# A change to a kernel

A Trainium2 kernel in Tile. Each change is traced through the code before it is run; then its result is given, and at the end why.

## The inputs

From the reference program:

~~~python
D_MODEL = 2048
BATCH = 1
SEQ = 256
DEPTH = 2
CONV_CH = D_MODEL // 2
CONV_WIDTH = 31
NSA_HEADS = 16
NSA_HEAD_DIM = 64
NSA_KV_GROUPS = 4
NSA_HPG = NSA_HEADS // NSA_KV_GROUPS
NSA_Q = NSA_HEADS * NSA_HEAD_DIM
NSA_KV = NSA_KV_GROUPS * NSA_HEAD_DIM
CMP_STRIDE = 16
CMP_BLOCK = 2 * CMP_STRIDE
CMP_HIDDEN = 256
SLC_BLOCK = 64
SLC_TOPK = 16
WINDOW = 512
Q_BLOCK = 128
FORCE_SCORE = 1.0e3
MIX_WIDTH = CONV_CH + NSA_Q
EVEN_SPLITS = (2 * CONV_CH, NSA_Q, NSA_KV, NSA_KV, NSA_KV, NSA_KV, NSA_KV, NSA_KV, 3 * NSA_HEADS)
EVEN_IN = 2 * CONV_CH + NSA_Q + 6 * NSA_KV + 3 * NSA_HEADS
HG_HEADS = 16
HG_DK = 128
HG_DV = D_MODEL // HG_HEADS
HG_CHUNK = 64
ODD_SPLITS = (HG_HEADS * HG_DK, HG_HEADS * HG_DK, HG_HEADS * HG_DV, HG_HEADS * HG_DV)
ODD_IN = 2 * HG_HEADS * HG_DK + 2 * HG_HEADS * HG_DV
FFN_HIDDEN = ((8 * D_MODEL // 3 + 255) // 256) * 256
N_EVEN = (DEPTH + 1) // 2
N_ODD = DEPTH // 2
EPS = 1e-6
TINY = 1e-30
_drawn_inputs = setup_inputs
def setup_inputs(seed: int = 0) -> dict:
    key = jax.random.key(seed)
    ks = jax.random.split(key, 20)
    dh = NSA_HEAD_DIM
    def nrm(k, shape, scale):
        return jax.random.normal(k, shape, jnp.float32) * scale
    return {
        "x": nrm(ks[0], (BATCH, SEQ, D_MODEL), 1.0),
        "norm_w": 1.0 + nrm(ks[1], (DEPTH, 2, D_MODEL), 0.02),
        "final_norm_w": 1.0 + nrm(ks[2], (D_MODEL,), 0.02),
        "ev_w_in": nrm(ks[3], (N_EVEN, D_MODEL, EVEN_IN), D_MODEL ** -0.5),
        "ev_conv_w": nrm(ks[4], (N_EVEN, CONV_WIDTH, 1, CONV_CH), CONV_WIDTH ** -0.5),
        "ev_conv_b": nrm(ks[5], (N_EVEN, CONV_CH), 0.02),
        "ev_conv_ln_w": 1.0 + nrm(ks[6], (N_EVEN, CONV_CH), 0.02),
        "ev_conv_ln_b": nrm(ks[7], (N_EVEN, CONV_CH), 0.02),
        "ev_cmp_pos": nrm(ks[8], (N_EVEN, 2, CMP_BLOCK, dh), 0.1),
        "ev_cmp_w1": nrm(ks[9], (N_EVEN, 2, CMP_BLOCK * dh, CMP_HIDDEN), (CMP_BLOCK * dh) ** -0.5),
        "ev_cmp_b1": nrm(ks[10], (N_EVEN, 2, CMP_HIDDEN), 0.02),
        "ev_cmp_w2": nrm(ks[11], (N_EVEN, 2, CMP_HIDDEN, dh), CMP_HIDDEN ** -0.5),
        "ev_cmp_b2": nrm(ks[12], (N_EVEN, 2, dh), 0.02),
        "ev_w_out": nrm(ks[13], (N_EVEN, MIX_WIDTH, D_MODEL), MIX_WIDTH ** -0.5),
        "od_w_in": nrm(ks[14], (N_ODD, D_MODEL, ODD_IN), D_MODEL ** -0.5),
        "od_lb_gamma": nrm(ks[15], (DEPTH, HG_HEADS * HG_DK), 0.5),
        "od_gnorm_w": 1.0 + nrm(ks[16], (N_ODD, HG_HEADS * HG_DV), 0.02),
        "od_w_out": nrm(ks[17], (N_ODD, HG_HEADS * HG_DV, D_MODEL), (HG_HEADS * HG_DV) ** -0.5),
        "ffn_w_gu": nrm(ks[18], (DEPTH, D_MODEL, 2 * FFN_HIDDEN), D_MODEL ** -0.5),
        "ffn_w_down": nrm(ks[19], (DEPTH, FFN_HIDDEN, D_MODEL), FFN_HIDDEN ** -0.5),
    }
def setup_inputs(seed=0):
    import zlib
    import numpy as np
    out = dict(_drawn_inputs(seed))
    spreads = {}
    factors = {'final_norm_w': 2.765,
     'ev_conv_ln_w': 3.846,
     'ev_conv_ln_b': 4.551,
     'ev_cmp_b1': 8.0,
     'ev_cmp_b2': 5.024,
     'od_gnorm_w': 6.31}
    for name, (base, spread) in spreads.items():
        noise = np.random.default_rng([zlib.crc32(name.encode()), seed]).standard_normal(out[name].shape)
        drawn = base * np.exp(spread * noise) if base else spread * noise
        out[name] = __import__('jax').numpy.asarray(drawn.astype(out[name].dtype))
    for name, factor in factors.items():
        out[name] = (out[name] * factor).astype(out[name].dtype)
    return out
~~~

## The kernel

This version passes the check below. Parts that the changes do not touch are left out, as marked.

~~~python
from contextlib import ExitStack
import numpy as np
import concourse.bacc as bacc
import concourse.bass as bass
import concourse.tile as tile
from concourse import mybir
from concourse.bass_utils import run_bass_kernel_spmd
F32 = mybir.dt.float32
F32R = mybir.dt.float32r
I32 = mybir.dt.int32
U8 = mybir.dt.uint8
AF = mybir.ActivationFunctionType
ALU = mybir.AluOpType
AX = mybir.AxisListType
S = 256
# ... lines 16 to 32 left out
    ("gamma", 32),
    ("b2k", 1),
    ("pos", 32),
    ("convw", 248),
    ("b2v", 64),
    ("qscale", 8),
    ("slope", 16),
    ("w2k", 256),
    ("w2v", 128),
    ("T0", 128),
    ("T1", 256),
    ("Tc", 32),
    ("cmask", 32),
    ("hmask", 400),
)
def _offsets(cols):
    out, at = {}, 0
    for name, n in cols:
        out[name] = (at, n)
        at += n
    return out, at
OFF_A, NA = _offsets(COLS_A)
OFF_B, NB = _offsets(COLS_B)
class Net:
    def __init__(self, ctx, tc, a):
        self.ctx, self.tc, self.nc, self.a = ctx, tc, tc.nc, a
        pool = lambda name, bufs=1, **kw: ctx.enter_context(tc.tile_pool(name=name, bufs=bufs, **kw))
        self.fix = pool("fix")
# ... lines 61 to 72 stand in the diff
        return f"{base}_{self.n}"
    def tile(self, pool, shape, tag, dtype=F32, bufs=None):
        return pool.tile(shape, dtype, tag=tag, name=self.nm(tag), bufs=bufs)
    def t256(self, tag, bufs=None):
        return self.tile(self.tp, [128, S], tag, bufs=bufs)
    def mx(self):
        return self.tile(self.ps_mx, [128, 512], "mx")
    def ca(self, name):
        o, n = OFF_A[name]
        return self.cst_a[:, o : o + n]
    def cb(self, name):
        o, n = OFF_B[name]
        return self.cst_b[:, o : o + n]
    def rest(self):
        pass
    def in_order(self):
        self.traced = len(self.nc.cur_bb.bb.instructions)
        self.newest = None
    def keep(self):
        new = self.nc.cur_bb.bb.instructions[self.traced :]
        self.traced += len(new)
        for ins in new:
            if ins.engine != mybir.EngineType.PE:
                continue
            if self.newest is not None:
                info = mybir.DependencyInfo(mybir.DependencyClass.NoSync, mybir.DependencyReason.DATA)
                self.tc.add_manual_dep(ins, self.newest, info, reason="in order")
            self.newest = ins.name
    def quarter(self, tag, shape=(128, 4, 2, S), dtype=F32R):
        return self.tile(self.act, list(shape), tag, dtype, bufs=1)
# ... lines 103 to 107 left out
            nc.vector.tensor_sub(lo, src, hi.bitcast(F32))
        else:
            nc.scalar.activation(hi, src, AF.Copy, scale=scale)
            nc.vector.scalar_tensor_tensor(lo, src, scale, hi.bitcast(F32), op0=ALU.mult, op1=ALU.subtract)
    def rsqrt(self, y, v, tag):
        nc = self.nc
        shape = list(v.shape)
        nc.vector.tensor_scalar(y.bitcast(I32), v.bitcast(I32), -0.5, 1597463007.0, op0=ALU.mult, op1=ALU.add)
        for _ in range(3):
            q = self.tile(self.tp, shape, tag + "q", bufs=2)
            nc.vector.tensor_mul(q, y, y)
            nc.vector.scalar_tensor_tensor(q, q, -0.5, v, op0=ALU.mult, op1=ALU.mult)
            nc.vector.scalar_tensor_tensor(y, q, 1.5, y, op0=ALU.add, op1=ALU.mult)
    def inv_rms(self, sums, n):
        nc = self.nc
        v = self.tile(self.tp, [128, 2], "rs_v", bufs=2)
        nc.vector.tensor_scalar(v, sums, 1.0 / n, EPS, op0=ALU.mult, op1=ALU.add)
        tok = self.tile(self.tp, [128, 2], "rs_tok", bufs=2)
        self.rsqrt(tok, v, "rs")
        diag = self.t256("rs_diag", bufs=1)
        for tb in range(2):
            nc.vector.tensor_scalar(
                diag[:, tb * 128 : tb * 128 + 128], self.ca("ident"), tok[:, tb : tb + 1], None, op0=ALU.mult
            )
        pb = self.mx()
        nc.tensor.matmul(pb[:, :S], self.ones, diag, start=True, stop=True)
        bc = self.t256("rs_bc", bufs=2)
        nc.scalar.copy(bc, pb[:, :S])
# ... lines 136 to 152 stand in the diff
                    hi = self.tile(self.wp, [128, 1024], "whi", F32R)
                    lo = self.tile(self.wp, [128, 1024], "wlo", F32R)
                m = nu * ncols
                rs = raw[:, u * ncols : u * ncols + m]
                self.lo_count += 1
                eng = nc.gpsimd if self.lo_pool[self.lo_count % len(self.lo_pool)] else nc.vector
                with self.tc.high_priority(offset=300):
                    nc.scalar.activation(hi[:, :m], rs, AF.Copy)
                    eng.tensor_sub(lo[:, :m], rs, hi[:, :m].bitcast(F32))
                hv = hi[:, :m].rearrange("p (k n) -> p k n", k=nu)
                lv = lo[:, :m].rearrange("p (k n) -> p k n", k=nu)
                yield k + u, nu, hv, lv
                u += nu
            k += nr
    def w_job(self, w, nkt, src, evac, joint=False, ncols=256):
        nc = self.nc
        widths = [min(128, ncols - c) for c in range(0, ncols, 128)]
        ps = [self.tile(self.ps_acc, [128, 512], "acc") for _ in widths]
        for k0, nu, hi, lo in self.units(w, nkt, ncols):
            last = k0 + nu == nkt
            for nt, m in enumerate(widths):
                c = slice(nt * 128, nt * 128 + m)
                o = ps[nt][:m]
                for i in range(nu):
                    k = k0 + i
                    a = src(k)
                    both = a.rearrange("p h t -> p (h t)")
                    h, l = hi[:, i, c], lo[:, i, c]
                    first, end = k == 0, k == nkt - 1
                    if joint:
                        nc.tensor.matmul(o[:, :S], h, a[:, 0, :], start=first, stop=False)
                        nc.tensor.matmul(o[:, :S], h, a[:, 1, :], start=False, stop=False)
                        nc.tensor.matmul(o[:, :S], l, a[:, 0, :], start=False, stop=end)
                    elif end:
                        nc.tensor.matmul(o[:, S:], l, a[:, 0, :], start=False, stop=False)
                        nc.tensor.matmul(o, h, both, start=first, stop=True)
                    else:
                        nc.tensor.matmul(o, h, both, start=first, stop=False)
                        nc.tensor.matmul(o[:, S:], l, a[:, 0, :], start=False, stop=False)
                if last:
                    with self.tc.high_priority(offset=600):
                        evac(nt, ps[nt])
                if joint and nt + 1 < len(widths):
                    yield
            yield
    def x_job(self, w, nkt, ncols, src, evac):
        nc = self.nc
        ps = [self.tile(self.ps_acc, [128, 512], "acc") for _ in range(2)]
        for k0, nu, hi, lo in self.units(w, nkt, ncols):
            last = k0 + nu == nkt
            for tb in range(2):
                t = slice(tb * 128, tb * 128 + 128)
                for i in range(nu):
                    k = k0 + i
                    o = ps[tb][:, :ncols]
                    nc.tensor.matmul(o, src(k)[:, 0, t], hi[:, i, :], start=(k == 0), stop=False)
                    nc.tensor.matmul(o, src(k)[:, 0, t], lo[:, i, :], start=False, stop=False)
                    nc.tensor.matmul(o, src(k)[:, 1, t], hi[:, i, :], start=False, stop=(k == nkt - 1))
                if last:
                    with self.tc.high_priority(offset=600):
                        evac(tb, ps[tb])
            yield
    def half_job(self, w, nkt, ncols, src, evac, keep):
        nc = self.nc
        have = []
        for tb in range(2):
            o = self.tile(self.ps_acc, [128, 512], "acc")[:, :ncols]
            t = slice(tb * 128, tb * 128 + 128)
            for k0, nu, hi, lo in have if tb else self.units(w, nkt, ncols, keep):
                if tb == 0:
                    have.append((k0, nu, hi, lo))
                for i in range(nu):
# ... lines 225 to 227 left out
                    nc.tensor.matmul(o, src(k)[:, 1, t], hi[:, i, :], start=False, stop=(k == nkt - 1))
                if k0 + nu == nkt:
                    with self.tc.high_priority(offset=600):
                        evac(tb, o)
                yield
    def drive(self, jobs, background=(), until=1.0):
        total = sum(n for n, _ in jobs) * until
        bg, done, i = list(background), 0, 0
        for _, g in jobs:
            for _ in g:
                i += 1
                upto = min(len(bg), int(len(bg) * i / total + 1e-6))
                while done < upto:
                    bg[done]()
                    done += 1
                if self.traced is not None:
                    self.keep()
        while done < len(bg):
            bg[done]()
            done += 1
    def total(self, ps):
        nc = self.nc
        c = self.t256("e_c")
        nc.scalar.copy(c, ps[:, S:])
        s = self.t256("e_s")
        nc.vector.tensor_add(s, ps[:, :S], c)
        return s
    def scaled(self, ps, tag="e_u", bufs=None):
        s = self.total(ps)
        u = self.t256(tag, bufs)
# ... lines 258 to 269 left out
    def turn_norm(self, c, w, xhl):
        nc = self.nc
        for f2 in range(4 * c, 4 * c + 4, 2):
            pt = self.mx()
            for i in range(4):
                f, tb = f2 + i // 2, i % 2
                x = self.x[:, tb, f * 128 : f * 128 + 128]
                nc.tensor.transpose(pt[:, i * 128 : i * 128 + 128], x, self.ca("ident"))
            for i in range(2):
                f = f2 + i
                self.split(xhl(f), pt[:, i * 256 : i * 256 + 256], w[:, f : f + 1])
# ... lines 281 to 302 left out
    def ffn(self, wgu, wdn, xhl, final, keep=None):
        nc = self.nc
        chunk = 0
        for s, (h0, nh) in enumerate(SLABS):
            mhl = self.quarters("mhl")
            jobs = []
            for p in range(nh // 2):
                gates = [None, None]
                def evac_a(nt, ps, gates=gates):
                    u = self.scaled(ps)
                    g = self.t256("f_g", bufs=4)
                    nc.scalar.activation(g, u, AF.Silu)
                    gates[nt] = g
                def evac_b(nt, ps, gates=gates, p=p):
                    u = self.scaled(ps)
                    h = self.t256("f_h", bufs=2)
                    nc.vector.tensor_mul(h, gates[nt], u)
                    self.split(mhl(2 * p + nt), h)
                jobs.append((4, self.w_job(wgu[chunk], KD, xhl, evac_a)))
                jobs.append((4, self.w_job(wgu[chunk + 1], KD, xhl, evac_b)))
                chunk += 2
            if s == 0:
                self.drive(jobs[:1], [self.norm_done], until=0.25)
                jobs = jobs[1:]
            self.drive(jobs)
            last = s == len(SLABS) - 1
            jobs = []
            for c in range(4):
# ... lines 331 to 334 left out
                if last and c == 3 and keep is not None:
                    jobs.append((nh, self.half_job(wdn[s][c], nh, 512, mhl, evac_d, keep)))
                else:
                    jobs.append((nh // 2, self.x_job(wdn[s][c], nh, 512, mhl, evac_d)))
            self.drive(jobs)
    def even(self, xhl, start, sums):
# ... lines 341 to 345 left out
        cin = self.tile(cv, [128, 8, PAD + S], "cin")
        cy = self.tile(cv, [128, 8, S], "cy")
# ... lines 348 to 351 left out
        def scaled(ps):
            u = self.t256("e_u")
            nc.vector.tensor_mul(u, ps[:, :S], self.bc)
            return u
        def job(c, evac, n=8):
            return (n, self.w_job(wi[c], KD, xhl, evac, joint=True))
        def evac_g(i):
            def f(nt, ps):
                g = self.t256("f_g", bufs=4)
                nc.scalar.activation(g, scaled(ps), AF.Sigmoid)
                nc.gpsimd.tensor_mul(g, g, self.bc)
                gates[2 * i + nt] = g
            return f
        def evac_a(i):
            def f(nt, ps):
                j = 2 * i + nt
                nc.vector.tensor_mul(cin[:, j, PAD:], ps[:, :S], gates[j])
            return f
        def conv_steps(i):
            st = {}
            def tap(b, t):
# ... lines 373 to 376 left out
                x, y = cin[:, j, t : t + S], st["y"][:, b]
# ... lines 378 to 383 left out
        def conv_job(i):
            return [job(2 * i, evac_g(i)), job(2 * i + 1, evac_a(i))]
        conv = [st for i in range(4) for st in conv_steps(i)]
        def ln_steps():
            st = {}
            w, b = self.cb("lnw"), self.cb("lnb")
            four = lambda t: t.unsqueeze(1).to_broadcast([128, 4, S])
            def mean(j0, j1):
                if j0 == 0:
                    st["m"] = self.mx()[:, :S]
                    six = self.t256("e_s")
# ... lines 395 to 401 left out
            def center(h):
                y = cy[:, 4 * h : 4 * h + 4]
                nc.vector.tensor_sub(y, y, four(st["m"]))
                q = st[h] = self.quarter(f"mhl{h}", (128, 4, S), F32)
                nc.scalar.activation(q, y, AF.Square)
                nc.vector.tensor_add(q[:, 0:2], q[:, 0:2], q[:, 2:4])
            def var():
                v = self.mx()[:, :S]
                for j in range(4):
                    nc.tensor.matmul(v, self.mean1024, st[j // 2][:, j % 2], start=(j == 0), stop=(j == 3))
                st["v"] = self.t256("rs_diag", bufs=1)
                nc.vector.tensor_scalar(st["v"], v, EPS, None, op0=ALU.add)
                st["r"] = self.t256("rs_bc", bufs=2)
            def root():
                self.rsqrt(st["r"], st["v"], "ln")
            def out(h):
                y = cy[:, 4 * h : 4 * h + 4]
                nc.vector.tensor_mul(y, y, four(st["r"]))
                for j in range(4 * h, 4 * h + 4):
                    nc.scalar.activation(cy[:, j], cy[:, j], AF.Silu, scale=w[:, j : j + 1], bias=b[:, j : j + 1])
# ... lines 422 to 428 left out
            rest = [self.rest]
            return [lambda: mean(0, 6)], (
                [lambda: mean(6, 8)] + two(center) + rest * 2 + [var, root] + two(out) + rest + two(parts)
            )
        kt = [self.tile(ep, [128, 2, 2, S], f"kt{P}", F32R) for P in range(2)]
        vt = [self.tile(ep, [128, 512], f"vt{tb}") for tb in range(2)]
        gt = self.tile(ep, [128, 2, 48], "gt")
        kc = [self.tile(ep, [128, 2, S], f"kc{kv}") for kv in range(2)]
# ... lines 437 to 440 left out
        def evac_k(br):
            def f(nt, ps):
                parts(kt[nt][:, 0, br], kt[nt][:, 1, br], scaled(ps))
# ... lines 444 to 446 left out
        def evac_gate(nt, ps):
            u = self.t256("e_u")
            nc.vector.tensor_mul(u[:48], ps[:48, :S], self.bc[:48])
            g = self.t256("f_g", bufs=4)
            nc.scalar.activation(g[:48], u[:48], AF.Sigmoid)
            self.gate_rows = g
        def turn_gates():
            pt = self.mx()
            for tb in range(2):
                nc.tensor.transpose(
                    pt[:, tb * 48 : tb * 48 + 48], self.gate_rows[:48, tb * 128 : tb * 128 + 128], self.ca("ident")[:48, :48]
                )
            nc.vector.tensor_copy(gt.rearrange("p b n -> p (b n)"), pt[:, :96])
        def evac_q(P, i):
            def f(nt, ps):
                j = 2 * i + nt
                if j == 0:
                    qs.append(self.quarter(f"mhl{2 + P}"))
                u = scaled(ps)
                sc = self.cb("qscale")[:, P * 4 + j : P * 4 + j + 1]
                self.split(qs[P][:, j], u, sc)
            return f
        def evac_c(kv):
            def f(nt, ps):
                nc.vector.tensor_mul(kc[kv][:, nt, :], ps[:, :S], self.bc)
            return f
        self.vbd = self.tile(ep, [128, 4, 4, 64], "vbd")
# ... lines 474 to 487 stand in the diff
        self.lo_pool = (0, 1, 1, 1)
        self.drive(
            conv_job(1)
            + conv_job(2)
            + conv_job(3)
            + [job(8, evac_k(0)), job(9, evac_k(1))]
            + [(8, self.x_job(a["ev_v"], KD, 512, xhl, evac_v))]
            + [(1, self.w_job(a["ev_gate"], KD, xhl, evac_gate, joint=True, ncols=48))]
            + [job(12 + i, evac_q(0, i)) for i in range(2)],
            conv[:-20] + ln_first + conv[-20:],
            until=0.98,
        )
        self.lo_pool = (0,)
        self.in_order()
        self.drive(
            [job(14 + i, evac_q(1, i)) for i in range(2)] + [job(10, evac_c(0)), job(11, evac_c(1))],
            ln_rest + [turn_gates],
            until=0.8,
        )
        cv_ctx.close()
        ns = self.ns = ns_ctx.enter_context(self.tc.tile_pool(name="ns", bufs=2))
        sums = []
        def both(P):
            def get():
                if not sums:
                    sums.append(self.quarter("xhl2", (128, 8, S), F32))
                return sums[0][:, 4 * P : 4 * P + 4]
# ... lines 515 to 531 left out
        for i in range(11):
            for late, k in ((3, "values"), (2, "turn0"), (2, "turn1"), (1, "weigh"), (0, "scores0"), (0, "scores1")):
                if 0 <= i - late < 8:
                    P, j = divmod(i - late, 4)
                    heads.append(lambda f=attn[P][0][k], j=j: f(j))
            if i < 3:
                heads += [self.rest] * 2
        first, other = heads[:40] + [self.rest], self.compress_steps(kc) + attn[0][1] + [self.rest] * 2
        def spread(x, y):
            at = [((i + 0.5) / len(z), f) for z in (x, y) for i, f in enumerate(z)]
            return [f for _, f in sorted(at, key=lambda t: t[0])]
        self.drive(out_jobs(0, 8), spread(first, other) + [self.rest] * 2)
        self.drive(out_jobs(8, 12), spread(heads[40:], attn[1][1][:-1]) + [self.rest] + attn[1][1][-1:], until=0.9)
# ... lines 545 to 548 left out
        self.drive(out_jobs(12, 16, xhl2))
# ... lines 550 to 552 left out
    def compress_steps(self, kc):
        nc, a = self.nc, self.a
        st = {}
        def gather(kv):
            t = kc[kv]
            mem = self.quarter(f"xhl{kv}", (128, 2 * S + KD * 60), F32)
            st["u", kv] = u = mem[:, 0 : 2 * S].rearrange("p (a t) -> p a t", a=2)
            st["f", kv] = mem[:, 2 * S :].rearrange("p (j g n) -> p j g n", j=KD, g=2)
            nc.scalar.dma_start(u[0:64], t[64:128])
            nc.scalar.dma_start(u[64:128], t[0:64])
        def blocks(kv, par):
            f, r = st["f", kv], slice(par * 64, par * 64 + 64)
            pos = self.cb("pos")[:, kv * 16 : kv * 16 + 16]
            for gp in range(2):
                src = kc[kv] if par == gp else st["u", kv]
                for nt in range(2):
                    v = src[r, nt, :].rearrange("p (n j two) -> p j n two", j=8, two=2)[:, :, :, par]
                    for jh in range(2):
                        j = slice(jh * 8, jh * 8 + 8)
                        nc.gpsimd.tensor_add(
                            f[r, j, gp, nt * 15 : nt * 15 + 15],
# ... lines 574 to 576 left out
        def first(r):
            raw = self.tile(self.wp, [128, 2048], "raw")
            rv = raw.rearrange("p (a k n) -> p a k n", a=2, k=4)
            for kv in range(2):
                nc.sync.dma_start(rv[:, kv], a["cmp_w1"][kv, :, r * 4 : r * 4 + 4, :])
# ... lines 582 to 585 left out
            for i in range(4):
                j = r * 4 + i
                for kv in range(2):
                    nc.tensor.matmul(
                        st["ps"][kv * 64 : kv * 64 + 60, 0:256],
                        st["f", kv][:, j].rearrange("p g n -> p (g n)"),
                        rv[:, kv, i],
# ... lines 593 to 595 left out
        def take():
            nc.scalar.copy(st["h"][0:60], st["ps"][0:60, 0:256])
            nc.vector.tensor_copy(st["h"][64:124], st["ps"][64:124, 0:256])
        def bias():
            st["z"] = self.tile(self.ep, [128, 2, 2, 60], "cz")
            pt = self.mx()
            for half in range(2):
                c = slice(half * 128, half * 128 + 128)
                nc.tensor.transpose(pt[:, c], st["h"][:, c], self.ca("ident"))
            for kv in range(2):
                for half in range(2):
                    b = self.cb("b1")[:, kv * 2 + half : kv * 2 + half + 1]
                    c = half * 128 + kv * 64
                    nc.vector.tensor_scalar(st["z"][:, kv, half], pt[:, c : c + 60], b, None, op0=ALU.add)
        def hidden():
# ... lines 611 to 614 left out
        def keys():
            w2 = self.cb("w2k").rearrange("p (h n) -> p h n", h=2)
            b2 = self.cb("b2k")
            ps = self.mx()
            for half in range(2):
                nc.tensor.matmul(ps[:, :60], w2[:, half, :], st["z"][:, 0, half], start=(half == 0), stop=(half == 1))
            kf = self.tile(self.ep, [128, 2, 16], "kcf")
            nc.vector.memset(kf, 0.0)
            for gp in range(2):
                r = slice(gp * 64, gp * 64 + 64)
                nc.vector.tensor_scalar(
                    kf[r, :, 0:15],
                    ps[r, gp * 30 : gp * 30 + 30].rearrange("p (a n) -> p a n", a=2),
                    b2[r],
                    None,
                    op0=ALU.add,
                )
            hi, lo = self.kcmp[:, 0, :, 96:112], self.kcmp[:, 1, :, 96:112]
            nc.scalar.activation(hi, kf, AF.Copy)
            nc.vector.tensor_sub(lo, kf, hi.bitcast(F32))
        def spread():
            st["rep"] = rep = self.quarter("xhl0", (128, 2, 4, 4, 32), F32)
            nc.gpsimd.memset(rep, 0.0)
            for half in range(2):
                for g in range(4):
                    c = (g % 2) * 30 + (g // 2) * 15
                    nc.gpsimd.tensor_copy(
                        rep[:, half, g, :, 0:15],
                        st["z"][:, 1, half, c : c + 15].unsqueeze(1).to_broadcast([128, 4, 15]),
                    )
        def values():
            w2 = self.cb("w2v").rearrange("p (h n) -> p h n", h=2)
            ps = self.mx()
            for g in range(4):
                for half in range(2):
                    nc.tensor.matmul(
                        ps[:, g * 64 : g * 64 + 64],
                        st["rep"][:, half, g].rearrange("p h n -> p (h n)"),
                        w2[:, half, :],
                        start=(half == 0),
                        stop=(half == 1),
                    )
            b2 = self.cb("b2v")
            for h in range(4):
                r = slice(h * 32, h * 32 + 32)
                nc.vector.tensor_add(
                    self.vbd[r, :, h, :],
                    ps[r, 0:256].rearrange("p (g d) -> p g d", g=4),
                    b2[r].unsqueeze(1).to_broadcast([32, 4, 64]),
                )
        out = [lambda: gather(0), lambda: gather(1)]
# ... lines 666 to 672 stand in the diff
        ident = self.ca("ident")
        tok = [slice(0, 128), slice(128, 256)]
        rows = [slice(0, 64), slice(64, 128)]
        st = {}
        def scores(tb, j):
            if tb == 0:
                z = [self.tile(self.ns, [128, 768], "a_z", bufs=4) for _ in range(2)]
                sm = self.tile(self.ns, [128, 2, 2, 2], "a_s", bufs=3)
                nm = self.tile(self.ns, [128, 8], "a_n", bufs=3)
                st[j] = [z, sm, [], nm]
            if True:
                z, sm, _, nm = st[j]
                n = 128 * (tb + 1)
                ps = [self.mx(), self.mx()]
                for i, (qi, ki) in enumerate(((0, 0), (0, 1), (1, 0))):
                    for half, r in enumerate(rows):
                        nc.tensor.matmul(
                            ps[half][:, : 2 * n].rearrange("p (b n) -> p b n", b=2),
                            q4[r, j, qi, tok[tb]],
                            kt[r, ki, :, 0:n],
                            start=(i == 0),
                            stop=(i == 2),
                        )
                for half in range(2):
                    for br in range(2):
                        c = tb * 256 + br * n
                        i = (half * 2 + tb) * 2 + br
# ... lines 700 to 709 left out
                    for br in range(2):
# ... lines 711 to 713 left out
                        nc.scalar.activation(
                            zz, zz, AF.Exp, scale=-1.0, bias=nm[:, i : i + 1], accum_out=sm[:, half, tb, br : br + 1]
                        )
        def weigh(j):
            z, sm = st[j][:2]
            smf = sm.rearrange("p a t b -> p (a t b)")
            nc.vector.tensor_scalar(smf, smf, TINY, None, op0=ALU.max)
            nc.vector.reciprocal(smf, smf)
            g = gt.rearrange("p t (b q a j) -> p q j a t b", b=3, q=2, a=2)[:, P, j]
            for half in range(2):
                nc.vector.tensor_mul(sm[:, half], sm[:, half], g[:, half, :, 1:3])
            for half in range(2):
                for tb in range(2):
                    n = 128 * (tb + 1)
                    for br in range(2):
                        c = tb * 256 + br * n
                        zz = z[half][:, c : c + n]
                        w = sm[:, half, tb, br : br + 1]
                        if half == 0:
                            nc.vector.tensor_scalar(zz, zz, w, None, op0=ALU.mult)
                        else:
                            nc.scalar.activation(zz, zz, AF.Copy, scale=w)
        def turn(half, j):
            if True:
                z = st[j][0][half]
                p1, p2 = self.mx(), self.mx()
                for br in range(2):
                    c = br * 256
                    nc.tensor.transpose(p1[:, c : c + 128], z[:, br * 128 : br * 128 + 128], ident)
# ... lines 743 to 750 stand in the diff
            pts = st.pop(j)[2]
            for i, (br, sb) in enumerate(((0, 0), (1, 0), (0, 1), (1, 1))):
                for half, r in enumerate(rows):
                    c = br * 256 + (2 * P + half) * 64
                    v = vt[sb][:, c : c + 64]
                    if sb:
                        nc.tensor.matmul(
                            po[r, 128:256], v, pts[half][:, 512 + br * 128 : 640 + br * 128], start=False, stop=(i == 3)
                        )
                    else:
# ... lines 761 to 767 stand in the diff
            steps[f"scores{i}"] = lambda j, i=i: scores(i, j)
        cs = {}
        def cmp_scores():
            mem = self.quarter(f"xhl{3 - 2 * P}", (128, 1280), F32)
            z = cs["z"] = mem[:, 0:256].rearrange("p (b h n) -> p b h n", b=2, h=8)
            cs["p"] = mem[:, 256:768].rearrange("p (h n) -> p h n", h=16)
            cs["t"] = mem[:, 768:1280]
            raw = [cs["t"][:, 0:256], cs["t"][:, 256:512]]
            ps = [self.mx(), self.mx()]
            for j in range(4):
                for i, (ki, qi) in enumerate(((0, 0), (0, 1), (1, 0))):
                    for half, r in enumerate(rows):
                        nc.tensor.matmul(
                            ps[half][:, :S],
                            self.kcmp[r, ki, P, 96 - 32 * j : 224 - 32 * j],
                            q4[r, j, qi],
                            start=(j == 0 and i == 0),
                            stop=(j == 3 and i == 2),
                        )
            for half in range(2):
                nc.scalar.copy(raw[half], ps[half][:, :S])
        def cmp_own():
            z = cs["z"]
            raw = [cs["t"][:, 0:256], cs["t"][:, 256:512]]
            pt = self.mx()
            for tb in range(2):
                for half in range(2):
                    c = (tb * 2 + half) * 128
                    nc.tensor.transpose(pt[:, c : c + 128], raw[half][:, tok[tb]], ident)
            tc_ = self.cb("Tc").rearrange("p (b n) -> p b n", b=2).unsqueeze(2).to_broadcast([128, 2, 8, 16])
            pv = pt.rearrange("p (b h n) -> p b h n", b=2, h=8)[:, :, :, 0:16]
# ... lines 799 to 825 left out
        def cmp_turn():
            pp = cs["p"]
            pt = self.mx()
            for half in range(2):
                for tb in range(2):
                    i, k = half * 2 + tb, tb * 8 + half * 4
                    nc.tensor.transpose(
                        pt[:, i * 128 : i * 128 + 128], pp[:, k : k + 4].rearrange("p h n -> p (h n)"), ident
                    )
            nc.scalar.copy(cs["t"], pt)
        def cmp_values(m):
            po = self.mx()
            for jj in range(2):
                for half, r in enumerate(rows):
                    nc.tensor.matmul(
                        po[r, jj * 256 : jj * 256 + 256],
# ... lines 842 to 846 left out
            for jj in range(2):
                j = 2 * m + jj
                u = self.t256("e_u")
                nc.vector.tensor_add(u, po[:, jj * 256 : jj * 256 + 256], o()[:, j])
                self.split(self.mhl(8 + 4 * P + j), u)
        rest = self.rest
        third = [cmp_scores, rest, cmp_own, cmp_exp, cmp_sum, rest, rest, cmp_turn, rest]
# ... lines 854 to 872 left out
    def odd(self, xhl):
# ... lines 874 to 880 left out
        for n in (64,) + (64, 32, 16) * len(LEVELS):
            m = hmask[:, 4 * o : 4 * o + 4 * n].rearrange("p (r t) -> p r t", r=4)
            nc.gpsimd.tensor_copy(m, self.cb("hmask")[:, o : o + n].unsqueeze(1).to_broadcast([128, 4, n]))
            masks.append(m)
            o += n
        G = [dict() for _ in range(4)]
        def evac_f(g, i):
            def f(nt, ps):
                hh = 2 * i + nt
# ... lines 890 to 892 left out
                c = slice(hh * S, hh * S + S)
                h = 4 * g + hh
                u = self.scaled(ps)
                s = self.t256("f_g", bufs=4)
# ... lines 897 to 903 left out
        def evac_q(g, i):
            def f(nt, ps):
                hh = 2 * i + nt
# ... lines 907 to 923 left out
        def jobs(g, what):
            out = []
            for w in what:
                if w in "fq":
                    ev = evac_f if w == "f" else evac_q
                    base = (0 if w == "f" else 8) + 2 * g
                    out += [(4, self.w_job(a["od_fq"][base + i], KD, xhl, ev(g, i))) for i in range(2)]
                else:
                    fn = AF.Copy if w == "i" else AF.Silu
                    base = (0 if w == "i" else 4) + g
                    out.append((8, self.x_job(a["od_ig"][base], KD, 512, xhl, evac_x(g, w, fn))))
            return out
        def tree(g):
# ... lines 937 to 953 left out
            def products(n):
# ... lines 955 to 959 left out
                st["ps"] = banks = [self.mx() for _ in range(0, 8, ni)]
# ... lines 961 to 969 left out
            def take(n, j0, j1):
# ... lines 971 to 1002 left out
            def halves():
                Q, K, A = st["Q"], st["K"], st["A"]
                nc.scalar.copy(A[0:64, :, 0:64], A[0:64, :, 64:128])
# ... lines 1006 to 1011 left out
                nc.scalar.copy(A[0:64, :, 64:128], pv[0:64])
# ... lines 1013 to 1017 left out
            def cross():
                Q, K = st["Q"], st["K"]
                ps = self.mx()
                for h in range(4):
                    nc.tensor.matmul(
                        ps[:, h * 128 : h * 128 + 128].rearrange("p (k n) -> p k n", k=2),
                        K[:, h * S : h * S + 128],
# ... lines 1025 to 1029 left out
                nc.scalar.copy(X, ps)
            out = []
            for n in range(len(LEVELS)):
                out += [lambda n=n: prepare(n), self.rest, lambda n=n: (products(n), rise(n))]
                m = 1 if n else 2
                out += [lambda n=n, j=j, m=m: take(n, j, j + m) for j in (0, m)]
            return out + [halves, cross, self.rest]
        def output(g):
            st = G[g]
            def mix():
                A, X, iv = st["A"], st["X"], st["i"]
                banks = [self.mx() for _ in range(2)]
# ... lines 1042 to 1057 left out
                        axis=AX.X,
                    )
                nc.vector.tensor_scalar(ss, ss, 1.0 / 128, EPS, op0=ALU.mult, op1=ALU.add)
                st["r"] = r = self.tile(op, [128, 8], "rr")
                self.rsqrt(r, ss, "or")
            def gate(tb):
                o, r, gv = st["o"], st["r"], st["g"]
                ov = o[:, tb].rearrange("p (h d) -> p h d", h=4)
                nc.gpsimd.tensor_mul(o[:, tb], o[:, tb], gv[tb])
                nc.vector.tensor_mul(ov, ov, r[:, tb * 4 : tb * 4 + 4].unsqueeze(2).to_broadcast([128, 4, 128]))
            def turn():
                banks = [self.mx() for _ in range(2)]
                for hp, pt in enumerate(banks):
                    for ii in range(2):
                        for tb in range(2):
                            c = ii * 256 + tb * 128
                            k = (hp * 2 + ii) * 128
                            nc.tensor.transpose(pt[:, c : c + 128], st["o"][:, tb, k : k + 128], ident)
                for hp, pt in enumerate(banks):
                    for ii in range(2):
                        h = 4 * g + 2 * hp + ii
                        self.split(mhl(h), pt[:, ii * 256 : ii * 256 + 256], self.cb("gnorm")[:, h : h + 1])
            return [mix, self.rest], [lambda: gate(0), lambda: gate(1), self.rest, turn]
        O = [output(g) for g in range(4)]
        js = jobs(0, "fqig")
        self.drive(js[:1], [self.norm_done], until=0.25)
        self.drive(js[1:])
        self.in_order()
# ... lines 1086 to 1093 stand in the diff
            def f(tb, ps):
                self.add_residual(c, tb, ps)
                then(c, tb)
            return f
        wo = a["od_out"]
        js = [(8, self.x_job(wo[c], KD, 512, mhl, evac_res(c))) for c in range(4)]
        self.drive(js[:1], O[3][1], until=0.5)
        self.traced = None
        self.drive(js[1:])
        op_ctx.close()
        return xhl2
    def run(self):
        nc, a = self.nc, self.a
        self.cst_a = self.tile(self.fix, [128, NA], "cst_a")
        self.cst_b = self.tile(self.fix, [128, NB], "cst_b")
        for name in ("nw", "ident"):
            o, n = OFF_A[name]
            load = nc.sync if name == "nw" else nc.scalar
            load.dma_start(self.cst_a[:, o : o + n], a["cst_a"][:, o : o + n])
        self.x = self.tile(self.fix, [128, 2, D], "x")
        self.ones = self.tile(self.fix, [128, 128], "ones")
        nc.vector.memset(self.ones, 1.0)
        self.mean1024 = self.tile(self.fix, [128, 128], "mean1024")
# ... lines 1117 to 1123 stand in the diff
        def first_norm(i):
            if i % 2 == 0:
                xw.append(self.quarter(f"mhl{i // 2}", (128, 2, 4, S), F32))
            x = xw[i // 2][:, 0, i % 2 * 2 : i % 2 * 2 + 2]
            nc.sync.dma_start(x, a["x"][:, 2 * i : 2 * i + 2, :])
            for j in range(2):
                f = 2 * i + j
                self.split(xhl(f), x[:, j], self.nw(0)[:, f : f + 1])
        def first_squares(h):
            if h == 0:
                self.tc.keep_in_program_order(nc.sync.dma_start(self.x, a["xt"]))
                self.ss = self.tile(self.tp, [128, 2, 2], "n_ss1", bufs=1)
            for tb in range(2):
                junk = xw[2 * h + tb][:, 1].rearrange("p a b -> p (a b)")
                x = self.x[:, tb, h * 1024 : h * 1024 + 1024]
                out = self.ss[:, tb, h : h + 1]
                if tb == 0:
                    nc.scalar.activation(junk, x, AF.Square, accum_out=out)
                else:
                    nc.vector.tensor_tensor_reduce(
                        out=junk, in0=x, in1=x, scale=1.0, scalar=0.0, op0=ALU.mult, op1=ALU.add, accum_out=out
                    )
# ... lines 1146 to 1152 stand in the diff
        self.ffn(a["gu0"], a["dn0"], xhl, self.to_norm(self.nw(2), nxt))
        xhl = self.odd(nxt)
        fw = self.ctx.enter_context(self.tc.tile_pool(name="fw", bufs=1))
        fnw = self.tile(fw, [128, D], "fnw")
        nc.sync.dma_start(fnw, a["fnw"])
        part = [None, None]
        def last(c, tb):
            self.square(c, tb)
            cols = [slice(i * 512, i * 512 + 512) for i in range(4)]
            x = [self.x[:, tb, i] for i in cols]
            if c < 3:
                nc.gpsimd.tensor_mul(x[c], x[c], fnw[:, cols[c]])
                if c == 2:
                    p = part[tb] = self.tile(self.tp, [128, 1], "l_p", bufs=2)
                    nc.vector.tensor_reduce(out=p, in_=self.ss[:, tb, 0:3], op=ALU.add, axis=AX.X)
                    nc.vector.tensor_scalar(p, p, EPS * D, None, op0=ALU.add)
                return
            h = self.tile(self.tp, [128, 1], "l_v", bufs=2)
            nc.vector.tensor_scalar(h, self.ss[:, tb, 3:4], part[tb], -0.5 / D, op0=ALU.add, op1=ALU.mult)
            r = self.tile(self.tp, [128, 1], "l_r", bufs=2)
            nc.vector.tensor_scalar(r.bitcast(I32), h.bitcast(I32), -0.5, 519526879.0, op0=ALU.mult, op1=ALU.add)
            q = self.tile(self.tp, [128, 1], "l_q", bufs=2)
            for _ in range(3):
                nc.vector.scalar_tensor_tensor(q, r, h, r, op0=ALU.mult, op1=ALU.mult)
                nc.vector.scalar_tensor_tensor(r, q, 1.5, r, op0=ALU.add, op1=ALU.mult)
            for i in (0, 1, 2, 3):
                if i == 3:
                    nc.vector.scalar_tensor_tensor(x[i], x[i], r, fnw[:, cols[i]], op0=ALU.mult, op1=ALU.mult)
# ... lines 1181 to 1186 left out
def _chunks(w, ncols):
    k, n = w.shape
    return np.ascontiguousarray(w.reshape(k // 128, 128, n // ncols, ncols).transpose(2, 1, 0, 3))
# ... lines 1190 to 1220 left out
def kernel(**inputs):
# ... lines 1222 to 1224 left out
    arr = {"x": np.ascontiguousarray(i["x"][0].T.reshape(KD, 128, S).transpose(1, 0, 2))}
# ... lines 1226 to 1236 left out
    parts.append(q[:, order].reshape(D, 1024))
# ... lines 1238 to 1249 left out
    for l in range(2):
        w = i["ffn_w_gu"][l].reshape(D, 2, HID // 256, 256).transpose(0, 2, 1, 3).reshape(D, 2 * HID)
        arr[f"gu{l}"] = _chunks(w, 256)
        for s, (h0, nh) in enumerate(SLABS):
            arr[f"dn{l}_{s}"] = _chunks(i["ffn_w_down"][l][h0 * 128 : (h0 + nh) * 128], 512)
# ... lines 1255 to 1268 left out
    arr["cst_a"] = np.ascontiguousarray(np.concatenate([c[n] for n, _ in COLS_A], 1), f)
    arr["cst_b"] = np.ascontiguousarray(np.concatenate([c[n] for n, _ in COLS_B], 1), f)
    nc = bacc.Bacc("TRN2", target_bir_lowering=False, num_devices=1)
    a = {n: nc.dram_tensor(f"in_{n}", v.shape, mybir.dt.from_np(v.dtype), kind="ExternalInput").ap() for n, v in arr.items()}
    for l in range(2):
        a[f"dn{l}"] = [a[f"dn{l}_{s}"] for s in range(len(SLABS))]
# ... lines 1275 to 1280 left out
    return np.ascontiguousarray(out.transpose(1, 0, 2).reshape(1, S, D))
~~~

## The check

Each version is built for the chip and then run in the instruction-level simulator with its race detector on. The run must end, and the outputs must be finite and agree with the reference within bounds. A version can fail by a data race, a semaphore race, a deadlock, NaN or inf, wrong values, a read of memory that it has not written, or a refusal by the build. The simulator fills memory that was never written with NaN and refuses most reads of bytes that still belong to an earlier tile. Tile gives a tile its slot at its first write; tiles of one tag take their slots in the order in which the code first writes them, while other ready work may be reordered; a deadlock over slots is found when the kernel is built.

## Change 1, to the kernel above

~~~diff
--- before.py
+++ after.py
@@ -61,12 +61,12 @@
         self.act = pool("act")
         self.wp = pool("wp", 3)
         self.tp = pool("tp", 3)
-        self.ps_acc = pool("ps_acc", 4, space=bass.MemoryType.PSUM)
-        self.ps_mx = pool("ps_mx", 4, space=bass.MemoryType.PSUM)
+        self.ps_acc = pool("ps_acc", 3, space=bass.MemoryType.PSUM)
+        self.ps_mx = pool("ps_mx", 5, space=bass.MemoryType.PSUM)
         self.n = 0
         self.lo_count, self.lo_pool = 0, (0,)
         self.raw_size = 2048
-        self.raw_first = [2, 2]
+        self.fine = True
         self.traced = None
     def nm(self, base):
         self.n += 1
@@ -136,17 +136,21 @@
         return tok, bc
     def units(self, w, nkt, ncols, keep=None):
         nc = self.nc
+        fine, self.fine = self.fine, False
         per_raw = max(1, self.raw_size // ncols)
-        per = max(1, 1024 // ncols)
+        per = max(1, (512 if fine else 1024) // ncols)
         k = 0
         while k < nkt:
-            nr = min(self.raw_first.pop(0) if self.raw_first else per_raw, nkt - k)
+            nr = min(per_raw, nkt - k)
             raw = self.tile(self.wp, [128, 2048], "raw")
             rv = raw[:, : nr * ncols].rearrange("p (k n) -> p k n", k=nr)
-            nc.sync.dma_start(rv, w[:, k : k + nr, :])
+            if not fine:
+                nc.sync.dma_start(rv, w[:, k : k + nr, :])
             u = 0
             while u < nr:
                 nu = min(per, nr - u)
+                if fine:
+                    nc.sync.dma_start(rv[:, u : u + nu], w[:, k + u : k + u + nu, :])
                 if keep is not None and (k + u) // per < 4:
                     hi, lo = (self.tile(keep, [128, 1024], f"{x}{(k + u) // per}", F32R) for x in ("khi", "klo"))
                 else:
@@ -474,14 +478,16 @@
         nc.gpsimd.memset(self.vbd, 0.0)
         self.kcmp = self.tile(ep, [128, 2, 2, 224], "kcmp", F32R)
         nc.gpsimd.memset(self.kcmp.bitcast(F32), 0.0)
-        self.raw_size = 1024
         held = []
+        def hold(nt, ps):
+            c = self.t256("f_h", bufs=2)
+            nc.scalar.copy(c, ps[:, :S])
+            held.append((nt, c))
         def first_gates():
             with self.tc.high_priority(offset=600):
-                for nt, ps in held:
-                    evac_g(0)(nt, ps)
-        self.drive([job(0, lambda nt, ps: held.append((nt, ps)), 10)], start, until=0.8)
-        self.raw_size = 2048
+                for nt, c in held:
+                    evac_g(0)(nt, c)
+        self.drive([job(0, hold, 16)], start, until=1.0)
         ln_first, ln_rest = ln_steps()
         sums = sums[:2] + [self.rest, lambda: self.tc.keep_in_program_order(nc.sync.dma_start(self.cst_b, a["cst_b"]))] + sums[2:]
         self.drive([job(1, evac_a(0))], [self.rest] + sums + [first_gates], until=0.75)
@@ -666,7 +672,7 @@
         out += [lambda kv=kv, par=par: blocks(kv, par) for kv in range(2) for par in range(2)]
         out += [lambda r=r: first(r) for r in range(4)]
         rest = [self.rest]
-        out += [take] + rest + [bias, hidden] + rest + [lambda: (keys(), spread())] + rest * 2
+        out += [take] + rest + [bias, hidden] + rest * 2 + [lambda: (keys(), spread())] + rest * 2
         return out + [values]
     def nsa(self, P, q4, kt, vt, gt, o):
         nc = self.nc
@@ -743,8 +749,9 @@
                     nc.tensor.transpose(p1[:, c + 128 : c + 256], z[:, 256 + c : 384 + c], ident)
                     nc.tensor.transpose(p2[:, br * 128 : br * 128 + 128], z[:, 384 + c : 512 + c], ident)
                 pt = self.tile(self.ns, [128, 768], "a_t", bufs=3)
-                nc.scalar.copy(pt[:, 0:512], p1)
-                nc.vector.tensor_copy(pt[:, 512:768], p2[:, 0:256])
+                with self.tc.high_priority(offset=300):
+                    nc.scalar.copy(pt[:, 0:512], p1)
+                    nc.vector.tensor_copy(pt[:, 512:768], p2[:, 0:256])
                 st[j][2].append(pt)
         def values(j):
             po = self.mx()
@@ -761,7 +768,8 @@
                         nc.tensor.matmul(
                             po[r, 0:256], v, pts[half][:, br * 256 : br * 256 + 256], start=(i == 0), stop=False
                         )
-            nc.scalar.copy(o()[:, j], po[:, 0:256])
+            with self.tc.high_priority(offset=300):
+                nc.scalar.copy(o()[:, j], po[:, 0:256])
         steps = {"values": values, "weigh": weigh}
         for i in range(2):
             steps[f"turn{i}"] = lambda j, i=i: turn(i, j)
@@ -1086,8 +1094,10 @@
         self.drive(jobs(1, "fqig"), tree(0) + O[0][0] + O[0][1])
         self.drive(jobs(2, "fqi"), tree(1) + O[1][0] + O[1][1])
         self.drive(jobs(3, "fqi"), tree(2) + O[2][0])
-        self.drive(jobs(2, "g"), tree(3)[:9])
-        self.drive(jobs(3, "g"), tree(3)[9:] + O[2][1] + O[3][0])
+        t, rest = tree(3), [self.rest]
+        self.drive(jobs(2, "g"), t[:10])
+        late = [t[10], *O[2][1][:2]] + rest + t[12:15] + rest + [t[15]] + rest + O[2][1][3:] + [t[16]] + rest * 2 + O[3][0]
+        self.drive(jobs(3, "g"), late)
         xhl2 = self.new_xhl()
         then = self.to_norm(self.nw(3), xhl2)
         def evac_res(c):
@@ -1117,7 +1127,7 @@
         nc.vector.memset(self.mean1024, 1.0 / 1024)
         nc.scalar.copy(self.tile(self.tp, [128, 1], "l_r", bufs=2), self.ones[:, 0:1])
         warm = self.mx()
-        for _ in range(14):
+        for _ in range(17):
             nc.tensor.matmul(warm[:, 0:128], self.ones, self.ones, start=True, stop=True)
         xhl = self.new_xhl()
         xw = []
@@ -1146,7 +1156,7 @@
         first_norm(0)
         xhl = self.even(
             xhl,
-            [lambda: first_norm(1), self.rest] + [lambda i=i: first_norm(i) for i in range(2, 8)],
+            [f for i in range(1, 8) for f in (self.rest, lambda i=i: first_norm(i))],
             [lambda: first_squares(0), lambda: first_squares(1), self.norm_done],
         )
         nxt = self.new_xhl()
~~~

### Trace

1. The diff, hunk by hunk:
   - Pools: `ps_acc` goes from 4 to 3 buffers and `ps_mx` from 4 to 5. `raw_first` is replaced by the flag `fine`.
   - `units`: the first call uses units of 512 columns and one DMA per unit into slices of tag `raw`; later calls use 1024 and one DMA per raw tile.
   - `even`: `hold` copies PSUM to tag `f_h` (2 buffers). The first job is declared with 16 steps and driven with `until=1.0`. `raw_size` stays 2048.
   - `compress_steps`: one more rest.
   - `nsa`: priorities around the copies in `turn` and `values`.
   - `odd`: the end of the tree is reordered by indices into `t` and `O[2][1]`.
   - `run`: 17 warm-up matmuls; the `start` list becomes rest, first_norm(1), rest, first_norm(2), up to first_norm(7).

2. PSUM space. Each acc or mx tile is [128, 512] fp32, which is 2 KiB and one bank. 3 + 5 = 8 banks, and the Trainium skill's PSUM page gives 8 banks per partition. It fits exactly.

3. Can three acc slots deadlock? `w_job` and `x_job` take at most two tiles each and `half_job` one at a time. Jobs are traced one after another, and each evacuates its own tiles in `evac`. The former holder across jobs was `held.append((nt, ps))`, read later by `first_gates`. It now keeps `c`, an SBUF tile, so the next job's second tile waits only on the copies in `hold`. Those depend on job 0's matmuls and nothing later. No cycle appears there.

4. `hold` operands. `nc.scalar.copy(c, ps[:, :S])` reads PSUM fp32 and writes SBUF, which ScalarE may do. `held` gets two tiles of `f_h` for nt 0 and 1, and the tag has two buffers. `evac_g` calls `scaled(c)`, whose `ps[:, :S]` is the whole [128, 256] tile. The shape is right.

5. `units` with `fine`, ncols = 256 and KD = 16 (the input is reshaped to KD x 128 rows of 2048). per_raw = 2048 // 256 = 8; per = 512 // 256 = 2. Raw tile 0 covers k = 0..7 with u = 0, 2, 4, 6. Raw tile 1 covers k = 8..15. Each slice `rv[:, u : u + nu]` is loaded before `rs = raw[:, u * ncols : u * ncols + m]` reads it, with m = 512: columns 0..511, then 512..1023, and so on. Source and destination slices agree. There are 8 units.

6. Step count of the first job. With `joint=True` there is one `yield` after nt = 0 and one after nt = 1, so 8 units give 16 yields. The declared 16 agrees. Unit U is traced after i = 2U yields have been counted, and its matmuls read `src(2U)` and `src(2U+1)`, that is xhl of those indices.

7. Who writes xhl(2U) and xhl(2U+1)? `self.split(xhl(f), ...)` inside `first_norm(U)`, with f = 2U and 2U + 1. `first_norm(0)` is called directly before `even`. The others are background entries. In the new list, first_norm(n) has index 2n - 1, so `done` must be at least 2U before unit U is traced.

8. Does `drive` get that far? len(bg) = 14, total = 16 * 1.0 = 16, and `upto = min(len(bg), int(len(bg) * i / total + 1e-6))`.
   - i = 1: int(0.875) = 0.
   - i = 2: int(1.75) = 1, so only the leading `self.rest` ran. Unit 1 then reads xhl(2) and xhl(3); it needs done = 2. First_norm(1) has not been traced.
   - i = 3: int(2.625) = 2, and first_norm(1) is traced now, after unit 1's nt = 0 matmuls.
   - i = 4: int(3.5) = 3. Unit 2 needs 4, and first_norm(2) is missing.
   - i = 8: int(7.0) = 7. Unit 4 needs 8.
   - i = 14: int(12.25) = 12. Unit 7 needs 14, so first_norm(7) is missing.
   Every unit from 1 onward starts with its moving operand unwritten.

9. Is the same arithmetic sound for the old version? There `raw_first` and raw_size 1024 gave units k = 0-1, 2-3, 4-7, 8-11, 12-15, which is 10 yields; total = 10 * 0.8 = 8 with 8 entries, so upto = i. At i = 2, first_norm(1) and the rest are done; at i = 4, first_norm(2) and (3); at i = 6, (4) and (5); at i = 8, (6) and (7). Each is just in time, which confirms the counting. The new list would need a total of at most 14, not 16.

10. Could Tile's ordering repair this? Dependencies are tracked from the access history in trace order. A matmul traced before the write of xhl(2) takes no dependency on that write; instead the later write is ordered after that read. Scheduling cannot put the producer first. Could bytes of a former tile lie there? `new_xhl` has just made the first xhl, so the bytes hold nothing valid. In quarter 0 only xhl(0) and xhl(1) are written, so the tile can have a slot while xhl(2) is unwritten. Quarter 1 (f = 4..7) has no write at all when unit 2 is traced.

11. Lines 341 to 351 at the head of `even` are left out and might touch `start`; the printed lines show no such thing. One entry in front would have broken the old version: 9 entries give 4 at i = 4, without first_norm(3).

12. Tree indices. `hmask` has 400 = 64 + 3 * 112 columns, so there are 3 levels. `tree` returns 5 * 3 + 3 = 18 entries: t[10] prepare(2), t[12] products, t[13] and t[14] takes, t[15] halves, t[16] cross. The omitted t[11] and t[17] are rests. `O[2][1]` has gate, gate, rest, turn; `[:2]` and `[3:]` keep all the work, and the order is preserved.

13. The other hunks. The extra rest in `compress_steps` does nothing. `high_priority` leaves dependencies alone. The 17 warm matmuls each use start and stop on one bank from TensorE, in queue order.

14. Weighing: the missing producers in step 8 are certain on every schedule, at unit 1 of the first job, before any other changed code matters. NaN in the sums would be a later sight of the same fault. The forecast is a read of memory that was never written.

Verdict before the run: it reads memory that it has not written, or goes out of bounds (chance of passing: 4 in 100).

### Result

The version read memory that it had not written, or went out of bounds.

~~~text
RuntimeError: Attempt to read data for sbuf tensor xhl0_9_104 (id: 13) accessed memory that's uninitialized
~~~

## Trying a fix

Step 8 found it: `xhl0_9_104` is a tile of quarter `xhl0`, and unit 1 reads its members 2 and 3 with `done` at 1 instead of 2. With 14 entries the total must be 14, and 16 * 0.875 gives that; the interleaved rests can stay.

~~~diff
--- before.py
+++ after.py
@@ -488,5 +488,5 @@
                 for nt, c in held:
                     evac_g(0)(nt, c)
-        self.drive([job(0, hold, 16)], start, until=1.0)
+        self.drive([job(0, hold, 16)], start, until=0.875)
         ln_first, ln_rest = ln_steps()
         sums = sums[:2] + [self.rest, lambda: self.tc.keep_in_program_order(nc.sync.dma_start(self.cst_b, a["cst_b"]))] + sums[2:]
~~~

With total 14.0, `upto` equals i up to 14, so at i = 2U `first_norm(U)` has just been traced before unit U, for U = 1 to 7. No tile or buffer is added. What remains is a fault the early stop hid: three acc slots, the `f_h` copies, or the reordered tree, whose printed lines look sound. An entry put in front of `start` on a left-out line is unlikely. Chance of passing: 90 in 100.

The patched version passed the check.

The passing run confirms the pacing count, and the patch cures the fault. It writes no wait by hand: with the trace order put right, Tile makes unit U's matmuls wait for the writes of `first_norm(U)`. It keeps every hunk and gives up only the slower pacing of `until=1.0`, so the last two of 16 yields bring no `start` entry. The try says that the total must be 14, which is too strict: as step 9 has it, the total must be at most 14, since a smaller one brings the entries earlier. No run tested the other hunks alone, and the patched version was not run on a chip.

## Why change 1 failed

The rule comes from the code and from how Tile takes dependencies: access history follows trace order, so a `self.split(xhl(f), ...)` traced after a matmul on the same bytes is ordered after that read. Before the change, 8 entries against a total of 10 * 0.8 = 8 kept the units just in time. A chip (not run) would be harmed: the matmul would multiply whatever bytes lie there.

The trace in hindsight. The forecast was right. Step 8 decided it, with the counts of steps 5 to 7 under it. Recounted, floor(1.75U) is 1, 3, 5, 7, 8, 10, 12 for U = 1 to 7 against the needed 2, 4, 6, 8, 10, 12, 14. Step 9's old counts and step 12's 18 tree entries also hold. Step 13 goes too far in saying that the extra rest in `compress_steps` does nothing: its call does nothing, but it is one more entry, so it moves the places that `spread` gives and the `upto` counts of `drive`. That did not bear on this failure, and the patched version keeps it and passes. Step 11 met left-out lines, but its argument from the old count stands, and the patched version, with `upto` equal to i up to 14, agrees. Step 12 took the left-out level count from `hmask`. The pass of the patched version settles the doubts over `hold` and the reordered tree for the simulator only; the doubt over a deadlock of three `acc` slots is settled by the build, where such a deadlock is found.

To carry over. When a change alters the yields of a job, its declared steps, `until`, the part of the operand that a unit reads, or the number or order of the background entries, recompute `upto` as it stands when each unit is traced. It must be greater than the index of every entry that writes that unit's operand.
